# A change to a kernel

A Trainium2 kernel in raw Bass. Each change is traced through the code before it is run; then its result is given, and at the end why.

## The inputs

From the reference program:

~~~python
D_MODEL = 2048
BATCH = 1
SEQ = 512
DEPTH = 1
DEC_BATCH = 8
DEC_SEQ = 16
PAST_LEN = 256
CHUNK = 64
GLA_HEADS = 4
GLA_DK = D_MODEL // 2
GLA_DV = D_MODEL
GLA_DK_HEAD = GLA_DK // GLA_HEADS
GLA_DV_HEAD = GLA_DV // GLA_HEADS
GLA_GATE_RANK = 16
GLA_GATE_NORM = 16.0
CONV_CH = D_MODEL // 2
CONV_WIDTH = 31
PEER_HEADS = 8
PEER_NKEYS = 128
PEER_EXPERTS = PEER_NKEYS * PEER_NKEYS
PEER_DQ = 256
PEER_DQ_HALF = PEER_DQ // 2
PEER_TOPK = 16
PEER_BLOCK = 128
EPS = 1e-6
IN_WIDTHS = (GLA_DK, GLA_DK, GLA_DV, GLA_DV, GLA_GATE_RANK, 2 * CONV_CH, D_MODEL, D_MODEL)
D_IN = GLA_DK * 2 + GLA_DV * 2 + GLA_GATE_RANK + 2 * CONV_CH + 2 * D_MODEL
kernel_name = 'hybrid_gla_conformer_peer_stream_step'
_drawn_inputs = setup_inputs
def setup_inputs(seed: int = 0) -> dict:
    key = jax.random.key(seed)
    ks = jax.random.split(key, 32)
    D = D_MODEL
    L = DEPTH
    def nrm(k, shape, s):
        return jax.random.normal(k, shape, jnp.float32) * s
    return {
        'x_prompt': nrm(ks[0], (BATCH, SEQ, D), 1.0),
        'x_sample': nrm(ks[1], (DEC_BATCH, DEC_SEQ, D), 1.0),
        'state_gla': nrm(ks[2], (L, DEC_BATCH, GLA_HEADS, GLA_DK_HEAD, GLA_DV_HEAD), 0.1),
        'cache_conv': nrm(ks[3], (L, DEC_BATCH, CONV_WIDTH - 1, CONV_CH), 0.5),
        'c_prompt': nrm(ks[4], (BATCH, D), 1.0),
        'c_sample': nrm(ks[5], (DEC_BATCH, D), 1.0),
        'w_ada': nrm(ks[6], (L, D, 6 * D), 0.5 * D ** -0.5),
        'b_ada': nrm(ks[7], (L, 6 * D), 0.02),
        'g_pre_mix': 1.0 + nrm(ks[8], (L, D), 0.02),
        'g_post_mix': 1.0 + nrm(ks[9], (L, D), 0.02),
        'w_in': nrm(ks[10], (L, D, D_IN), D ** -0.5),
        'w_alpha_up': nrm(ks[11], (L, GLA_GATE_RANK, GLA_DK), GLA_GATE_RANK ** -0.5),
        'b_alpha': nrm(ks[12], (L, GLA_DK), 0.1),
        'g_gla_out': 1.0 + nrm(ks[13], (L, GLA_DV_HEAD), 0.02),
        'w_gla_o': nrm(ks[14], (L, GLA_DV, D), GLA_DV ** -0.5),
        'w_dw': nrm(ks[15], (L, CONV_WIDTH, CONV_CH), CONV_WIDTH ** -0.5),
        'b_dw': nrm(ks[16], (L, CONV_CH), 0.02),
        'g_conv_ln': 1.0 + nrm(ks[17], (L, CONV_CH), 0.02),
        'b_conv_ln': nrm(ks[18], (L, CONV_CH), 0.02),
        'w_conv_o': nrm(ks[19], (L, CONV_CH, D), CONV_CH ** -0.5),
        'w_out': nrm(ks[20], (L, D, D), D ** -0.5),
        'g_pre_ffn': 1.0 + nrm(ks[21], (L, D), 0.02),
        'g_post_ffn': 1.0 + nrm(ks[22], (L, D), 0.02),
        'w_pq': nrm(ks[23], (L, D, PEER_HEADS * PEER_DQ), D ** -0.5),
        'k_sub1': nrm(ks[24], (L, PEER_NKEYS, PEER_DQ_HALF), PEER_DQ_HALF ** -0.5),
        'k_sub2': nrm(ks[25], (L, PEER_NKEYS, PEER_DQ_HALF), PEER_DQ_HALF ** -0.5),
        'u_exp': nrm(ks[26], (L, PEER_EXPERTS, D), D ** -0.5),
        'v_exp': nrm(ks[27], (L, PEER_EXPERTS, D), 0.25),
    }
def setup_inputs(seed=0):
    import zlib
    import numpy as np
    out = dict(_drawn_inputs(seed))
    spreads = {}
    factors = {'g_gla_out': 2.719, 'b_conv_ln': 2.904, 'g_post_ffn': 8.0}
    for name, (base, spread) in spreads.items():
        noise = np.random.default_rng([zlib.crc32(name.encode()), seed]).standard_normal(out[name].shape)
        drawn = base * np.exp(spread * noise) if base else spread * noise
        out[name] = __import__('jax').numpy.asarray(drawn.astype(out[name].dtype))
    for name, factor in factors.items():
        out[name] = (out[name] * factor).astype(out[name].dtype)
    return out
~~~

## The kernel

This version passes the check below. Parts that the changes do not touch are left out, as marked.

~~~python
from contextlib import ExitStack, contextmanager
import numpy as np
import concourse.bass as bass
from concourse import mybir
F32 = mybir.dt.float32
F32R = mybir.dt.float32r
U32 = mybir.dt.uint32
ALU = mybir.AluOpType
ACT = mybir.ActivationFunctionType
AX = mybir.AxisListType
P = 128
D = 2048
NP_TOK = 512
STREAMS = 8
ST_TOK = 16
NTOK = NP_TOK + STREAMS * ST_TOK
TT = NTOK // P
TP = NP_TOK // P
KD = D // P
NSEQ = 1 + STREAMS
# ... lines 21 to 23 left out
DVH = 512
DK = HEADS * DKH
DV = HEADS * DVH
RANK = 16
CC = 1024
CT = CC // P
TAPS = 31
HIST = TAPS - 1
# ... lines 32 to 35 left out
EPS = 1e-6
GATE_NORM = 16.0
NCOL = 512
QK = 4
QPC = KD // QK
# ... lines 41 to 46 left out
K_ID, K_CUMP, K_RESTP, K_CUMS, K_RESTS, K_ONES, K_IOTA = (P * n for n in range(7))
K_INDP = 7 * P
K_INDS = K_INDP + 2
# ... lines 50 to 52 left out
DN = ND * P
GT = tuple(range(ND, TT))
UNIT = 1024
# ... lines 56 to 68 left out
    spread = np.zeros((NSEQ, NTOK), np.float32)
# ... lines 70 to 75 left out
        self.eng, self.sem, self.base, self.n = eng, sem, 0, 0
    def mark(self, ins):
        ins.then_inc(self.sem, 1)
        self.n += 1
        return ins
    def sync(self, back=0):
        self.eng.wait_ge(self.sem, self.base + (self.n - back))
    def enter(self, i, per):
        self.outer, self.before = (self.base, self.n), self.base + self.n
        self.base, self.n, self.per = i * per + self.before, 0, per
    def leave_step(self):
        assert self.n == self.per, (self.n, self.per)
    def leave(self, steps):
        self.base, self.n = self.before + steps * self.per, 0
# ... lines 90 to 93 left out
def _build(nc, a, stack):
    stage_sems = []
    def sem(name):
        stage_sems.append(nc.alloc_semaphore(name))
        return stage_sems[-1]
    @contextmanager
    def stage():
        before = len(stage_sems)
        with ExitStack() as st, nc.Block() as block:
            yield st, block
        nc.clear_and_free_semaphores(stage_sems[before:])
        del stage_sems[before:]
        nc.all_engine_barrier()
    def dram(name, shape, dt=F32):
        return nc.dram_tensor(name, shape, dt).ap()
# ... lines 109 to 114 stand in the diff
    d_u = dram("d_u", (NTOK, CC))
    d_o = dram("d_o", (NTOK, DV))
    d_mb, d_m, d_mix = (dram(n, (NTOK, D)) for n in ("d_mb", "d_m", "d_mix"))
    d_x2, d_h2, d_q = (dram(n, (NTOK, D)) for n in ("d_x2", "d_h2", "d_q"))
# ... lines 119 to 125 stand in the diff
    half = 4 * TT * KD * P
    act_hi = nc.alloc_sbuf_tensor_at("act_hi", [P, TT, KD, P], F32R, offset=area)
    act_lo = nc.alloc_sbuf_tensor_at("act_lo", [P, TT, KD, P], F32R, offset=area + half)
# ... lines 129 to 132 left out
    ps = stack.enter_context(nc.psum_tensor("ps", [P, 8, NCOL], F32))
    ident = kc[:, K_ID:K_ID + P]
# ... lines 135 to 138 left out
    acc_done = sem("acc_done")
    bank_free = sem("bank_free")
# ... lines 141 to 143 left out
    t_taken = sem("t_taken")
    t_hi = sem("t_hi")
    store_gate = sem("store_gate")
    links = {}
    def link(eng, name):
        if name not in links:
            links[name] = Link(eng, {"act": l_act, "dve": l_dve, "pool": l_pool}[name])
        links[name].eng = eng
        return links[name]
    def load_quarter(sp, c, q, src):
        sp.wait_ge(w_split, c * QPC + (q + 1))
        sp.dma_start(w_in_st[:, q], src).then_inc(w_landed[q], 16)
    def split_hi(act, c, q, sums):
        act.wait_ge(w_landed[q], c * 16 + 16)
        if q == 1:
            act.wait_ge(acc_done, sums)
        else:
            act.wait_ge(w_used, c * (QPC - 1) + max(q, 1))
        act.activation(w_hi[:, q % 2], w_in_st[:, q], ACT.Copy).then_inc(w_hi_done, 1)
    def split_lo(dve, c, q):
        dve.wait_ge(w_hi_done, c * QPC + (q + 1))
        dve.tensor_tensor(w_lo[:, q % 2], w_in_st[:, q], w_hi[:, q % 2].bitcast(F32),
                          ALU.subtract).then_inc(w_split, 1)
# ... lines 167 to 170 left out
    def multiply_chunk(pe, c, g, quarters=QPC, q0=0, between=None):
# ... lines 172 to 188 left out
    def rows(w, col, q):
        return w[q * QK * P:(q + 1) * QK * P, bass.ds(col, NCOL)].rearrange("(k p) n -> p k n", p=P)
    NA = 6 * D // NCOL
# ... lines 192 to 194 left out
    with stage() as (st, block):
# ... lines 196 to 199 left out
        mod = sb(st, "mod", [NSEQ, 6 * D])
        g9 = sb(st, "n1_g9", [NSEQ, D])
        mod_t = sb(st, "mod_t", [P, 2, KD, 10])
        nss = sb(st, "n1_ss", [P, 4, TT])
        s_c, s_b, s_csplit, s_modout = sem("s_c"), sem("s_b"), sem("s_csplit"), sem("s_modout")
        s_csig, mod_read = sem("s_csig"), sem("mod_read")
        s_g9, x_in = sem("n1_g9"), [sem(f"n1_x{t}") for t in range(TT)]
        x_squared, x_var, x_std, x_rstd, x_scaled = (
# ... lines 208 to 215 stand in the diff
        def _(sp):
            sp.dma_start(c_in[:], a["cT"]).then_inc(s_c, 16)
            for c in range(NA):
                for q in range(QPC):
                    load_quarter(sp, c, q, a["w_ada"][c * QPC + q])
            for q in range(QPC):
                load_quarter(sp, NA, q, rows(a["w_in"], C_Q, q))
        @block.gpsimd
        def _(pool):
            pool.dma_start(kc[:], a["consts"]).then_inc(s_const, 16)
            pool.dma_start(mod[:], a["b_ada"].broadcast_to([NSEQ, 6 * D])).then_inc(s_b, 16)
            for t in range(TT):
# ... lines 228 to 233 stand in the diff
                rows_k = x_t[:, TP, k].rearrange("p (j n) -> p j n", j=STREAMS)
                by_stream = [mod_t[:, m, k, 1:NSEQ].unsqueeze(2).broadcast_to([P, STREAMS, ST_TOK]) for m in range(2)]
# ... lines 236 to 244 stand in the diff
            act.wait_ge(s_c, 16)
            act.activation(c_sig[:], c_in[:], ACT.Sigmoid).then_inc(s_csig, 1)
# ... lines 247 to 274 left out
            for c in range(NA):
                for q in range(QPC):
                    split_hi(act, c, q, c + 1)
                extras(c)
            split_hi(act, NA, 0, 0)
# ... lines 280 to 285 stand in the diff
            lk.mark(dve.tensor_tensor(c_in[:], c_in[:], c_sig[:], ALU.mult))
            lk.sync()
            lk.mark(dve.tensor_copy(c_hi[:, :, 0:NSEQ], c_in[:]))
# ... lines 289 to 296 left out
            def extras(c):
# ... lines 298 to 303 left out
                if c == MT - 1:
                    dve.wait_ge(s_g9, 16)
                    dve.wait_ge(mod_read, 8)
                    dve.scalar_tensor_tensor(out=mod[:, D:2 * D], in0=mod[:, D:2 * D], scalar=1.0, in1=g9[:],
                                             op0=ALU.add, op1=ALU.mult).then_inc(gain_done, 1)
                if c == MT + 1:
                    dve.wait_ge(mt_ready, 1)
# ... lines 311 to 316 stand in the diff
            split_lo(dve, 0, 0)
            for c in range(NA):
                for q in range(1, QPC):
# ... lines 320 to 324 left out
        def _(pe):
# ... lines 326 to 330 left out
            for c in range(NA):
# ... lines 332 to 352 left out
                if c == MT:
                    pe.wait_ge(gain_done, 1)
                    for m in range(2 * KD):
# ... lines 356 to 361 stand in the diff
    t_count = [0]
    def transpose_group(pe, G, g, src):
        pe.wait_ge(t_taken, G + 1)
        for j in range(4):
            mm = pe.transpose(ps[:, 4 + g, j * P:(j + 1) * P], src[:, j * P:(j + 1) * P], ident)
        mm.then_inc(t_ready, 1)
    def take_hi(act, G, g, t):
        act.wait_ge(t_ready, G + 1)
        act.activation(act_hi[:, bass.ds(t, 1), 4 * g:4 * g + 4].rearrange("p o j n -> p (o j n)"),
                       ps[:, 4 + g], ACT.Copy).then_inc(t_hi, 1)
    def take_lo(dve, G, g, t):
        dve.wait_ge(t_hi, G + 1)
        dve.tensor_tensor(act_lo[:, bass.ds(t, 1), 4 * g:4 * g + 4].rearrange("p o j n -> p (o j n)"),
# ... lines 375 to 512 stand in the diff
    c_v0 = c_q0 + 2 * NHALF
    c_u0 = c_v0 + DV // NCOL
# ... lines 515 to 522 left out
    at = np.cumsum([0, NTOK, HIST + NP_TOK, STREAMS * (HIST + ST_TOK), NP_TOK, NTOK - NP_TOK, TAPS + 1]).tolist()
# ... lines 524 to 536 left out
        ob = sb(st, "ob", [P, TT, NCOL])
# ... lines 538 to 544 left out
        ob_free, kout_free = sem("ob_free"), sem("kout_free")
        s_ob = [sem(f"s_ob{t}") for t in range(TT)]
# ... lines 547 to 675 left out
        def take(act, g, outs, func, dst=None):
# ... lines 677 to 847 left out
        ob = sb(st, "ob4", [P, TT, NCOL])
        mean, rstd = xw[:, 0:NTOK], xw[:, NTOK:2 * NTOK]
        sq = xw[:, 2 * NTOK:4 * NTOK].rearrange("p (a n) -> p a n", a=2)
        s_lnp, s_sum, s_mean, s_cent, s_sq, s_var = (sem("c4_" + n) for n in ("lnp", "sum", "mean", "cent", "sq", "var"))
        s_std, s_norm, s_silu, s_yhi, s_ylo, s_vs = (sem("c4_" + n) for n in ("std", "norm", "silu", "yhi", "ylo", "vs"))
        ob_free, s_gate = sem("c4_obfree"), sem("c4_gate")
        s_ob = [sem(f"c4_ob{t}") for t in range(TT)]
        s_cache = sem("s_cache")
        @block.sync
        def _(sp):
            sp.dma_start(lnp[:], a["lnp"]).then_inc(s_lnp, 16)
            with sp.Fori(0, N_CV) as i:
                for q in range(QPC):
                    load_quarter(sp, i + c_cv0, q, rows(a["w_conv_o"], i * (2 * NCOL) + q // 2 * NCOL, q % 2))
# ... lines 862 to 976 left out
    with stage() as (st, block):
        NS = 3
# ... lines 979 to 989 left out
        sq = sb(st, "sq", [P, DVH])
        ss = sb(st, "ss3", [P, TT, 4])
# ... lines 992 to 995 left out
        s_zero = sem("s_zero")
# ... lines 997 to 1173 left out
        def _(dve):
# ... lines 1175 to 1198 left out
            with dve.Fori(0, HEADS) as h:
                lk.enter(h, NU + TT)
                dve.wait_ge(s_dec, h * 16 + 16)
                for t in range(TT):
# ... lines 1203 to 1216 left out
                    dve.scalar_tensor_tensor(out=o_sb[:, t % NS], in0=ps[:, 2 + t % 2], scalar=ss[:, t, 3:4],
                                             in1=rt[:, t % NS], op0=ALU.mult, op1=ALU.mult).then_inc(post_done, 1)
                    if t == TP:
                        for j in range(STREAMS):
# ... lines 1221 to 1227 stand in the diff
            ob = sb(st, name + "_ob", [P, TT, NCOL])
            s_x = [sem(f"{name}_x{g}") for g in range(4)]
            ob_free, s_gate = sem(name + "_obfree"), sem(name + "_gate")
            s_ob = [sem(f"{name}_ob{t}") for t in range(TT)]
# ... lines 1232 to 1235 left out
            def _(sp):
                for q in range(QPC):
                    load_quarter(sp, c0, q, rows(weight, 0, q))
                if src is not None:
                    with sp.Fori(0, TT) as t:
                        for g in range(4):
                            sp.wait_ge(t_taken, t * 4 + (G0 + g + 1))
                            sp.dma_start(xt[:, g], src[bass.ds(t * P, P), g * NCOL:(g + 1) * NCOL]).then_inc(s_x[g], 16)
# ... lines 1244 to 1249 stand in the diff
                with pool.Fori(0, n_ch) as i:
                    for t in range(TT):
                        pool.wait_ge(bank_free, (i + g0) * TT + (TT + t + 1))
                        pool.sem_inc(store_gate, 1)
                        pool.dma_start(dst[t * P:(t + 1) * P, bass.ds(i * NCOL, NCOL)], ob[:, t]).then_inc(s_ob[t], 16)
                    for t in range(TT):
                        pool.wait_ge(s_ob[t], i * 16 + 16)
                        pool.sem_inc(ob_free, 1)
            @block.tensor
            def _(pe):
                if src is not None:
                    with pe.Fori(0, TT) as t:
                        for g in range(4):
                            pe.wait_ge(s_x[g], t * 16 + 16)
                            transpose_group(pe, t * 4 + (G0 + g), g, xt[:, g])
                    pe.wait_ge(t_taken, G0 + 4 * TT + 4)
                with pe.Fori(0, n_ch) as i:
                    multiply_chunk(pe, i + c0, i + g0)
            @block.scalar
            def _(act):
# ... lines 1270 to 1276 left out
                def step(i, last):
                    for q in range(1, QPC):
                        split_hi(act, i + c0, q, (i + g0) * TT + acc_base)
                        if q == 1 and gated:
                            act.wait_ge(bank_free, (i + g0) * TT + TT)
                            for t in range(TT):
# ... lines 1283 to 1289 stand in the diff
                            act.wait_ge(acc_done, (i + g0) * TT + (acc_base + t + 1))
                            act.wait_ge(ob_free, i * TT + (t + 1))
                            act.activation(ob[:, t], ps[:, t], ACT.Copy).then_inc(bank_free, 1)
# ... lines 1293 to 1296 left out
            def _(dve):
                lk = link(dve, "dve")
                split_lo(dve, c0, 0)
                if src is not None:
                    with dve.Fori(0, TT) as t:
                        for g in range(4):
                            take_lo(dve, t * 4 + (G0 + g), g, t)
# ... lines 1304 to 1310 stand in the diff
                        for t in range(TT):
                            dve.wait_ge(acc_done, (i + g0) * TT + (acc_base + t + 1))
                            dve.wait_ge(ob_free, i * TT + (t + 1))
# ... lines 1314 to 1316 left out
                with dve.Fori(0, n_ch - 1) as i:
# ... lines 1318 to 1320 left out
                    if gated:
                        lk.leave_step()
# ... lines 1323 to 1337 stand in the diff
    put_all = sb(stack, "put_all", [P, TT * SLOTS], U32)
    lk = link(None, "dve")
    route(nc, a, stage, sem, sb, kc, ps, (idx_all, wt_all, put_all), d_q, d_mod, d_post, d_wT, lk)
# ... lines 1341 to 1346 left out
def route(nc, a, stage, sem, sb, kc, ps, route_sb, d_q, d_mod, d_post, d_wT, lk):
    idx_all, wt_all, put_all = route_sb
    ident = kc[:, K_ID:K_ID + P]
    NH = 2 * PH
    with stage() as (st, block):
# ... lines 1352 to 1368 left out
        s_q, s_keys, q_turned, q_taken = sem("r_q"), sem("r_keys"), sem("r_turned"), sem("r_taken")
        q_free = sem("r_qfree")
# ... lines 1371 to 1381 stand in the diff
            pool.wait_ge(s_clear, 16 * NZ)
            pool.wait_ge(route_done, 1)
            for s in range(SLOTS):
                if s % TOPK == 0 and s > 0:
                    pool.wait_ge(s_put, 16 * s)
                put_weights(pool, d_wT, put_all, wt_all, s, s_put)
            pool.wait_ge(s_put, 16 * SLOTS)
# ... lines 1389 to 1406 stand in the diff
            with pe.Fori(0, TT) as t:
                pe.wait_ge(s_q, t * 16 + 16)
# ... lines 1409 to 1439 left out
        def _(dve):
            lk.eng = dve
# ... lines 1442 to 1449 stand in the diff
            def top16(n, values, best, where):
                for r in range(2):
                    eight = slice(8 * r, 8 * r + 8)
# ... lines 1453 to 1517 left out
def experts(nc, a, stage, sem, sb, ps, route_sb, act_hi, act_lo, area, d_post, d_wT, d_g, d_x2, d_h2):
    idx_all, wt_all, put_all = route_sb
    half = 4 * TT * KD * P
    spare = 4 * ND * KD * P
    NG = len(GT)
    NS = NG * SLOTS
# ... lines 1524 to 1547 left out
        ss = sb(st, "x_ss", [P, TT, 4])
# ... lines 1549 to 1559 left out
        s_put = sem("x_put")
        x_in = [sem(f"x_x{t}") for t in range(TT)]
        p_in = [sem(f"x_p{g}") for g in range(2)]
        s_ss, s_ms, s_sd, s_rs, s_f, y_done, s_y = (sem("x_" + n) for n in ("ss", "ms", "sd", "rs", "f", "y", "out"))
# ... lines 1564 to 1802 left out
    k, spread = constants()
# ... lines 1804 to 1850 left out
~~~

## The check

Each version is built for the chip and then run in the instruction-level simulator with its race detector on. The run must end, and the outputs must be finite and agree with the reference within bounds. A version can fail by a data race, a semaphore race, a deadlock, NaN or inf, wrong values, a read of memory that it has not written, or a refusal by the build. The simulator fills memory that was never written with NaN and refuses most reads of bytes that still belong to an earlier tile. The race detector takes semaphore waits and drains, with what follows from them, as order. Queue order serves between TensorE's matmuls and transposes, except in the row-tile case below; on another engine it does not order a compute instruction's write after an earlier compute instruction's read, whatever the distance. It also counts as data races, when nothing orders them, two engines on one PSUM bank and 32-partition quadrant, reads included; two matmuls from different row tiles of one tiling mode into one bank and quadrant; and two Pool instructions in which different Q7 cores both read or both write the same 16 partitions, the cores being counted from each operand's start partition. A wait on an engine's compute instruction covers its earlier compute instructions. Most reads of SBUF or PSUM bytes last written under another tensor's name are refused, padding included.

## Change 1, to the kernel above

~~~diff
--- before.py
+++ after.py
@@ -109,6 +109,7 @@
     def sb(st, name, shape, dt=F32):
         return st.enter_context(nc.sbuf_tensor(name, shape, dt))
     d_mod = dram("d_mod", (NSEQ, 6 * D))
+    d_mod2t = dram("d_mod2t", (P, 2 * KD * 10))
     d_qin, d_kin, d_kout = (dram(n, (NTOK, DK)) for n in ("d_qin", "d_kin", "d_kout"))
     d_v, d_r = dram("d_v", (NTOK, DV)), dram("d_r", (NTOK, DV))
     d_gates = dram("d_gates", (NTOK, 2 * D))
@@ -119,7 +120,7 @@
     d_decay = dram("d_decay", (P, DK // P, 2 * TP + STREAMS))
     d_wT = dram("d_wT", (NKEY, P, DN))
     d_g = dram("d_g", (NKEY, P, DN))
-    d_post = dram("d_post", (NSEQ, D))
+    d_post = d_mod[:, 5 * D:6 * D]
     kc = sb(stack, "kc", [P, K_END])
     area = -(-nc.sbuf_base // 32) * 32
     sb(stack, "act_area", [P, 2 * TT * KD * P])
@@ -208,8 +209,9 @@
             sem("n1_" + n) for n in ("squared", "var", "std", "rstd", "scaled"))
         xt_ready, xt_taken = sem("n1_turned"), sem("n1_taken")
         gain_done, mt_ready, mt_taken = sem("n1_gain"), sem("n1_mtready"), sem("n1_mttaken")
+        m2_ready, m2_taken, m2_clear = sem("n2_mtready"), sem("n2_mttaken"), sem("n2_mtclear")
         h_prompt, h_sample, h_hi = sem("n1_prompt"), sem("n1_sample"), sem("n1_hi")
-        SCALE0, TURN0, MT, AFF0 = 7, 8, 10, 14
+        SCALE0, TURN0, MT, AFF0, POST1, SCALE2 = 7, 8, 10, 14, 12, 20
         def affine_ks(c):
             return range(2 * (c - AFF0), 2 * (c - AFF0) + 2) if AFF0 <= c < AFF0 + KD // 2 else ()
         @block.sync
@@ -228,6 +230,8 @@
                 pool.dma_start(x_rows[:, t], a["x"][t * P:(t + 1) * P, :]).then_inc(x_in[t], 16)
             pool.dma_start(g9[:], a["g_pre_mix"].broadcast_to([NSEQ, D])).then_inc(s_g9, 16)
             pool.wait_ge(s_const, 16)
+            pool.wait_ge(gain_done, 1)
+            pool.dma_start(g9[:], a["g_post_mix"].broadcast_to([NSEQ, D])).then_inc(s_g9, 16)
             pool.wait_ge(mt_taken, 1)
             pool.wait_ge(xt_taken, GROUPS)
             for k in range(KD):
@@ -236,9 +240,14 @@
                 pool.tensor_tensor(rows_k, rows_k, by_stream[1], ALU.mult).then_inc(h_sample, 1)
                 pool.wait_ge(h_sample, 2 * k + 1)
                 pool.tensor_tensor(rows_k, rows_k, by_stream[0], ALU.add).then_inc(h_sample, 1)
-            pool.wait_ge(mod_read, NA)
+            for n, name in ((1, "g_pre_ffn"), (2, "g_post_ffn")):
+                pool.wait_ge(gain_done, n + 1)
+                pool.dma_start(g9[:], a[name].broadcast_to([NSEQ, D])).then_inc(s_g9, 16)
+            pool.wait_ge(m2_taken, 1)
+            pool.dma_start(d_mod2t, mod_t[:].rearrange("p m k s -> p (m k s)")).then_inc(s_modout, 16)
+            pool.wait_ge(gain_done, 4)
             pool.dma_start(d_mod, mod[:]).then_inc(s_modout, 16)
-            pool.wait_ge(s_modout, 16)
+            pool.wait_ge(s_modout, 32)
         @block.scalar
         def _(act):
             act.sem_inc(w_split, QPC)
@@ -280,6 +289,7 @@
         @block.vector
         def _(dve):
             lk = link(dve, "dve")
+            dve.memset(ps[:, 3, 0:2 * KD * 10], 0.0).then_inc(m2_clear, 1)
             lk.mark(dve.memset(c_hi[:].bitcast(F32), 0.0))
             lk.mark(dve.memset(c_lo[:].bitcast(F32), 0.0))
             dve.wait_ge(s_csig, 1)
@@ -311,6 +321,22 @@
                     dve.tensor_copy(mod_t[:].rearrange("p m k s -> p (m k) s")[:, :, 0:NSEQ],
                                     ps[:, 2, 0:2 * KD * 10].rearrange("p (m s) -> p m s", s=10)[:, :, 0:NSEQ]
                                     ).then_inc(mt_taken, 1)
+                if c == POST1 or c == NA - 1:
+                    n, at = (1, 2 * D) if c == POST1 else (3, 5 * D)
+                    dve.wait_ge(s_g9, 16 * (n + 1))
+                    dve.wait_ge(mod_read, c + 1)
+                    dve.tensor_tensor(mod[:, at:at + D], mod[:, at:at + D], g9[:], ALU.mult).then_inc(gain_done, 1)
+                if c == SCALE2:
+                    dve.wait_ge(s_g9, 48)
+                    dve.wait_ge(mod_read, c + 1)
+                    dve.scalar_tensor_tensor(out=mod[:, 4 * D:5 * D], in0=mod[:, 4 * D:5 * D], scalar=1.0, in1=g9[:],
+                                             op0=ALU.add, op1=ALU.mult).then_inc(gain_done, 1)
+                if c == NA - 1:
+                    dve.wait_ge(m2_ready, 1)
+                    dve.wait_ge(h_prompt, KD)
+                    dve.wait_ge(h_sample, 2 * KD)
+                    dve.tensor_copy(mod_t[:].rearrange("p m k s -> p (m k s)"), ps[:, 3, 0:2 * KD * 10]
+                                    ).then_inc(m2_taken, 1)
                 for k in affine_ks(c - 1):
                     dve.wait_ge(h_hi, k + 1)
                     dve.tensor_tensor(act_lo[:, :, k], x_t[:, :, k], act_hi[:, :, k].bitcast(F32), ALU.subtract)
@@ -356,6 +382,13 @@
                         mm = pe.transpose(ps[:, 2, 10 * m:10 * m + NSEQ], mod[:, m * P:(m + 1) * P],
                                           kc[0:NSEQ, K_ID:K_ID + NSEQ])
                     mm.then_inc(mt_ready, 1)
+                if c == SCALE2 + 1:
+                    pe.wait_ge(gain_done, 3)
+                    pe.wait_ge(m2_clear, 1)
+                    for m in range(2 * KD):
+                        mm = pe.transpose(ps[:, 3, 10 * m:10 * m + NSEQ], mod[:, 3 * D + m * P:3 * D + (m + 1) * P],
+                                          kc[0:NSEQ, K_ID:K_ID + NSEQ])
+                    mm.then_inc(m2_ready, 1)
     chunks = NA
     sums = 0
     acc_base = 1 + NA
@@ -375,138 +408,6 @@
                           ps[:, 4 + g],
                           act_hi[:, bass.ds(t, 1), 4 * g:4 * g + 4].rearrange("p o j n -> p (o j n)").bitcast(F32),
                           ALU.subtract).then_inc(t_taken, 1)
-    def norm_stage(name, src, col_shift, col_scale, g_row, G0, credit, residual=None):
-        with stage() as (st, block):
-            xt = sb(st, name + "_x", [P, D])
-            ht = sb(st, name + "_h", [P, D])
-            gain = sb(st, name + "_gain", [NSEQ, D])
-            shift = sb(st, name + "_shift", [NSEQ, D])
-            g9 = ht[0:NSEQ]
-            rowsel = sb(st, name + "_rowsel", [NSEQ, P])
-            ss = sb(st, name + "_ss", [P, 8])
-            if residual is not None:
-                post = sb(st, name + "_post", [NSEQ, D])
-                xr = sb(st, name + "_xr", [P, D])
-                gp = xt[0:NSEQ]
-                s_xr, s_mss, s_mvar, s_mstd, s_x2, s_kept, xr_free = (
-                    sem(name + n) for n in ("_xr", "_mss", "_mvar", "_mstd", "_x2", "_kept", "_xrfree"))
-            s_mod, s_x = sem(name + "_mod"), sem(name + "_x")
-            s_gain, s_ss, s_var, s_std = (sem(name + n) for n in ("_gain", "_ss", "_var", "_std"))
-            e_ready = sem(name + "_eready")
-            h_ready = sem(name + "_hready")
-            n_e = 8 if residual is None else 12
-            @block.sync
-            def _(sp):
-                sp.dma_start(gain[:], d_mod[:, col_scale:col_scale + D]).then_inc(s_mod, 16)
-                sp.dma_start(shift[:], d_mod[:, col_shift:col_shift + D]).then_inc(s_mod, 16)
-                sp.dma_start(g9, g_row.broadcast_to([NSEQ, D])).then_inc(s_mod, 16)
-                if residual is not None:
-                    sp.dma_start(post[:], d_mod[:, 2 * D:3 * D]).then_inc(s_mod, 16)
-                    sp.dma_start(gp, a["g_post_mix"].broadcast_to([NSEQ, D])).then_inc(s_mod, 16)
-                    sp.wait_ge(s_gain, 2)
-                with sp.Fori(0, TT) as t:
-                    if residual is None:
-                        sp.wait_ge(h_ready, t * 4 + 2)
-                    else:
-                        sp.wait_ge(xr_free, t + 1)
-                        sp.dma_start(xr[:], residual[bass.ds(t * P, P), :]).then_inc(s_xr, 16)
-                    sp.dma_start(xt[:], src[bass.ds(t * P, P), :]).then_inc(s_x, 16)
-                    sp.dma_start(rowsel[:], a["spread"][:, bass.ds(t * P, P)]).then_inc(s_x, 16)
-            @block.scalar
-            def _(act):
-                if credit:
-                    act.sem_inc(t_taken, 4)
-                act.sem_inc(h_ready, 2)
-                act.wait_ge(s_gain, 1 if residual is None else 2)
-                with act.Fori(0, TT) as t:
-                    act.wait_ge(s_x, t * 32 + 32)
-                    act.wait_ge(t_taken, t * 4 + (G0 + 4))
-                    if residual is not None:
-                        act.wait_ge(xr_free, t + 1)
-                        act.activation(ht[:], xt[:], ACT.Square, accum_out=ss[:, 4:5]).then_inc(s_mss, 1)
-                        act.wait_ge(s_mvar, t + 1)
-                        act.activation(ss[:, 6:7], ss[:, 5:6], ACT.Sqrt).then_inc(s_mstd, 1)
-                        act.wait_ge(s_x2, t * 4 + 4)
-                    act.activation(ht[:], xt[:], ACT.Square, accum_out=ss[:, 0:1]).then_inc(s_ss, 1)
-                    act.wait_ge(s_var, t + 1)
-                    act.activation(ss[:, 2:3], ss[:, 1:2], ACT.Sqrt).then_inc(s_std, 1)
-                    for g in range(4):
-                        take_hi(act, t * 4 + (G0 + g), g, t)
-            @block.vector
-            def _(dve):
-                lk = link(dve, "dve")
-                dve.wait_ge(s_mod, 48 if residual is None else 80)
-                dve.scalar_tensor_tensor(out=gain[:], in0=gain[:], scalar=1.0, in1=g9,
-                                         op0=ALU.add, op1=ALU.mult).then_inc(s_gain, 1)
-                if residual is not None:
-                    dve.tensor_tensor(post[:], post[:], gp, ALU.mult).then_inc(s_gain, 1)
-                with dve.Fori(0, TT) as t:
-                    lk.enter(t, 5 + (5 if residual is not None else 0))
-                    if residual is not None:
-                        dve.wait_ge(s_mss, t + 1)
-                        dve.tensor_scalar(ss[:, 5:6], ss[:, 4:5], 1.0 / D, EPS, ALU.mult, ALU.add).then_inc(s_mvar, 1)
-                        dve.wait_ge(s_mstd, t + 1)
-                        lk.mark(dve.reciprocal(ss[:, 7:8], ss[:, 6:7]))
-                        lk.sync()
-                        dve.wait_ge(s_xr, t * 16 + 16)
-                        for g in range(4):
-                            cols = slice(g * NCOL, (g + 1) * NCOL)
-                            dve.wait_ge(e_ready, t * n_e + (g + 1))
-                            lk.mark(dve.scalar_tensor_tensor(out=xt[:, cols], in0=xt[:, cols], scalar=ss[:, 7:8],
-                                                             in1=ps[:, g % 4], op0=ALU.mult, op1=ALU.mult))
-                            lk.sync()
-                            dve.tensor_tensor(xt[:, cols], xt[:, cols], xr[:, cols], ALU.add).then_inc(s_x2, 1)
-                        dve.wait_ge(s_x2, t * 4 + 4)
-                    dve.wait_ge(s_ss, t + 1)
-                    dve.tensor_scalar(ss[:, 1:2], ss[:, 0:1], 1.0 / D, EPS, ALU.mult, ALU.add).then_inc(s_var, 1)
-                    dve.wait_ge(s_std, t + 1)
-                    lk.mark(dve.reciprocal(ss[:, 3:4], ss[:, 2:3]))
-                    lk.sync()
-                    for g in range(4):
-                        cols = slice(g * NCOL, (g + 1) * NCOL)
-                        dve.wait_ge(e_ready, t * n_e + (n_e - 8 + 2 * g + 1))
-                        lk.mark(dve.scalar_tensor_tensor(out=ht[:, cols], in0=xt[:, cols], scalar=ss[:, 3:4],
-                                                         in1=ps[:, g % 2], op0=ALU.mult, op1=ALU.mult))
-                        dve.wait_ge(e_ready, t * n_e + (n_e - 8 + 2 * g + 2))
-                        lk.sync()
-                        dve.tensor_tensor(ht[:, cols], ht[:, cols], ps[:, 2 + g % 2], ALU.add).then_inc(h_ready, 1)
-                        if g > 0:
-                            take_lo(dve, t * 4 + (G0 + g - 1), g - 1, t)
-                    take_lo(dve, t * 4 + (G0 + 3), 3, t)
-                    lk.leave_step()
-                lk.leave(TT)
-            if residual is not None:
-                @block.gpsimd
-                def _(pool):
-                    pool.sem_inc(xr_free, 1)
-                    with pool.Fori(0, TT) as t:
-                        pool.wait_ge(s_x2, t * 4 + 4)
-                        pool.sem_inc(store_gate, 1)
-                        pool.dma_start(d_x2[bass.ds(t * P, P), :], xt[:]).then_inc(s_kept, 16)
-                        pool.wait_ge(h_ready, t * 4 + 6)
-                        pool.sem_inc(store_gate, 1)
-                        pool.dma_start(d_h2[bass.ds(t * P, P), :], ht[:]).then_inc(s_kept, 16)
-                        pool.wait_ge(s_kept, t * 32 + 32)
-                        pool.sem_inc(xr_free, 1)
-            @block.tensor
-            def _(pe):
-                pe.wait_ge(s_gain, 1 if residual is None else 2)
-                with pe.Fori(0, TT) as t:
-                    pe.wait_ge(s_x, t * 32 + 32)
-                    if residual is not None:
-                        pe.wait_ge(h_ready, t * 4 + 2)
-                        for g in range(4):
-                            pe.matmul(ps[:, g], rowsel[:], post[:, g * NCOL:(g + 1) * NCOL], start=True,
-                                      stop=True).then_inc(e_ready, 1)
-                        pe.wait_ge(s_x2, t * 4 + 4)
-                    for g in range(4):
-                        cols = slice(g * NCOL, (g + 1) * NCOL)
-                        pe.wait_ge(h_ready, t * 4 + (g + 1))
-                        pe.matmul(ps[:, g % 2], rowsel[:], gain[:, cols], start=True, stop=True).then_inc(e_ready, 1)
-                        pe.matmul(ps[:, 2 + g % 2], rowsel[:], shift[:, cols], start=True, stop=True).then_inc(e_ready, 1)
-                    for g in range(4):
-                        pe.wait_ge(h_ready, t * 4 + (g + 3))
-                        transpose_group(pe, t * 4 + (G0 + g), g, ht[:, g * NCOL:(g + 1) * NCOL])
     t_groups = 0
     NHALF = DK // NCOL
     c_q0 = NA
@@ -1221,7 +1122,7 @@
                             update(h, NCI + j)
                 lk.leave_step()
             lk.leave(HEADS)
-    def project_stage(name, weight, dst, c0, g0, src=None, G0=0, gated=False, credit=False):
+    def project_stage(name, weight, dst, c0, g0, src=None, G0=0, gated=False, credit=False, then=None):
         n_ch = D // NCOL
         with stage() as (st, block):
             xt = sb(st, name + "_x", [P, 4, NCOL])
@@ -1244,6 +1145,9 @@
                 with sp.Fori(1, n_ch) as i:
                     for q in range(QPC):
                         load_quarter(sp, i + c0, q, rows(weight, i * NCOL, q))
+                if then is not None:
+                    for q in range(QPC):
+                        load_quarter(sp, c0 + n_ch, q, rows(then, 0, q))
             @block.gpsimd
             def _(pool):
                 pool.sem_inc(ob_free, TT)
@@ -1283,7 +1187,7 @@
                                 tile = (slice(t * P, (t + 1) * P), bass.ds(i * NCOL, NCOL))
                                 act.dma_start(gt[:, t], d_gates[tile]).then_inc(s_gate, 16)
                                 act.dma_start(mt[:, t], d_mb[tile]).then_inc(s_gate, 16)
-                    if not last:
+                    if not last or then is not None:
                         split_hi(act, i + (c0 + 1), 0, acc_base)
                     if not gated:
                         for t in range(TT):
@@ -1304,7 +1208,7 @@
                 def step(i, last):
                     for q in range(1, QPC):
                         split_lo(dve, i + c0, q)
-                    if not last:
+                    if not last or then is not None:
                         split_lo(dve, i + (c0 + 1), 0)
                     if gated:
                         dve.wait_ge(s_gate, i * (32 * TT) + 32 * TT)
@@ -1323,15 +1227,241 @@
                 if gated:
                     lk.leave(n_ch - 1)
                 step(n_ch - 1, True)
+    def mid_stage(c_m, g_m, c_p, g_p, G0):
+        n_ch = D // NCOL
+        room = -(-nc.sbuf_base // 32) * 32
+        rows2 = nc.alloc_sbuf_tensor_at("n2_rows", [P, TT, D], F32, offset=area)
+        turned2 = nc.alloc_sbuf_tensor_at("n2_turned", [P, TT, KD, P], F32, offset=area + half)
+        with stage() as (st, block):
+            room = -(-nc.sbuf_base // 32) * 32
+            sb(st, "mid_room", [P, 6 * NCOL])
+            xt = nc.alloc_sbuf_tensor_at("mid_x", [P, 4, NCOL], F32, offset=room)
+            xres = nc.alloc_sbuf_tensor_at("mid_res", [P, D], F32, offset=room)
+            postc = nc.alloc_sbuf_tensor_at("mid_post", [P, 2, NCOL], F32, offset=room + 16 * NCOL)
+            ob = nc.alloc_sbuf_tensor_at("mid_ob", [P, TT, NCOL], F32, offset=room)
+            x2 = sb(st, "mid_x2", [P, TT, D])
+            m2t = sb(st, "mid_m2t", [P, 2, KD, 10])
+            grow = x2[:, 0]
+            sqs = sb(st, "mid_sqs", [P, TT, n_ch])
+            ns = sb(st, "mid_ns", [P, 8, TT])
+            s_x = [sem(f"mid_x{g}") for g in range(4)]
+            s_m2t, post_in, mo_sq = sem("mid_m2t"), sem("mid_postin"), sem("mid_mosq")
+            v1_sum, v1_var, v1_std, v1_rstd = (sem("mid_1" + n) for n in ("sum", "var", "std", "rstd"))
+            x_in, x2_done = sem("mid_xin"), sem("mid_x2done")
+            v2_sq, v2_var, v2_std, v2_rstd = (sem("mid_2" + n) for n in ("sq", "var", "std", "rstd"))
+            scaled, nt_ready, nt_taken = sem("mid_scaled"), sem("mid_ntready"), sem("mid_nttaken")
+            h_prompt, h_sample, h_hi, h_lo = (sem("mid_h" + n) for n in ("prompt", "sample", "hi", "lo"))
+            x2_kept, rows_in, rows_used, row_h, h_kept = (
+                sem("mid_" + n) for n in ("x2kept", "rowsin", "rowsused", "rowh", "hkept"))
+            ob_free, s_ob = sem("mid_obfree"), [sem(f"mid_ob{t}") for t in range(TT)]
+            def last_mo(t):
+                return (g_m + n_ch - 1) * TT + acc_base + t + 1
+            @block.sync
+            def _(sp):
+                for t in range(TT):
+                    for g in range(4):
+                        sp.wait_ge(t_taken, t * 4 + (G0 + g + 1))
+                        sp.dma_start(xt[:, g], d_m[t * P:(t + 1) * P, g * NCOL:(g + 1) * NCOL]).then_inc(s_x[g], 16)
+                    if t == 0:
+                        sp.dma_start(m2t[:].rearrange("p m k s -> p (m k s)"), d_mod2t).then_inc(s_m2t, 16)
+                for i in range(n_ch):
+                    if i > 0:
+                        for q in range(QPC):
+                            load_quarter(sp, c_m + i, q, rows(a["w_out"], i * NCOL, q))
+                        sp.wait_ge(bank_free, (g_m + i + 1) * TT)
+                    at = slice(2 * D + i * NCOL, 2 * D + (i + 1) * NCOL)
+                    sp.dma_start(postc[:, 0], d_mod[0:1, at].broadcast_to([P, NCOL])).then_inc(post_in, 16)
+                    for j in range(STREAMS):
+                        sp.dma_start(postc[j * ST_TOK:(j + 1) * ST_TOK, 1],
+                                     d_mod[1 + j:2 + j, at].broadcast_to([ST_TOK, NCOL])).then_inc(post_in, 16)
+                sp.wait_ge(t_taken, G0 + 4 * TT + 4)
+                sp.dma_start(xres[:], a["x"][0:P, :]).then_inc(x_in, 16)
+                for q in range(QPC):
+                    load_quarter(sp, c_p, q, rows(a["w_pq"], 0, q))
+                for t in range(1, TT):
+                    sp.wait_ge(x2_done, t)
+                    sp.dma_start(xres[:], a["x"][t * P:(t + 1) * P, :]).then_inc(x_in, 16)
+                for i in range(1, n_ch):
+                    for q in range(QPC):
+                        load_quarter(sp, c_p + i, q, rows(a["w_pq"], i * NCOL, q))
+            @block.gpsimd
+            def _(pool):
+                pool.sem_inc(ob_free, TT)
+                for t in range(TT):
+                    pool.wait_ge(x2_done, t + 1)
+                    pool.dma_start(d_x2[t * P:(t + 1) * P, :], x2[:, t]).then_inc(x2_kept, 16)
+                pool.wait_ge(s_m2t, 16)
+                pool.wait_ge(nt_taken, 4 * TT)
+                for k in range(KD):
+                    rows_k = turned2[:, TP, k].rearrange("p (j n) -> p j n", j=STREAMS)
+                    by_stream = [m2t[:, m, k, 1:NSEQ].unsqueeze(2).broadcast_to([P, STREAMS, ST_TOK]) for m in range(2)]
+                    pool.tensor_tensor(rows_k, rows_k, by_stream[1], ALU.mult).then_inc(h_sample, 1)
+                    pool.wait_ge(h_sample, 2 * k + 1)
+                    pool.tensor_tensor(rows_k, rows_k, by_stream[0], ALU.add).then_inc(h_sample, 1)
+                def row_load(n, kind, at):
+                    if kind == 0:
+                        pool.dma_start(grow, d_mod[0:1, at:at + D].broadcast_to([P, D])).then_inc(rows_in, 16)
+                        return n + 16
+                    for j in range(STREAMS):
+                        pool.dma_start(grow[j * ST_TOK:(j + 1) * ST_TOK],
+                                       d_mod[1 + j:2 + j, at:at + D].broadcast_to([ST_TOK, D])).then_inc(rows_in, 16)
+                    return n + 16 * STREAMS
+                pool.wait_ge(x2_kept, 16 * TT)
+                pool.wait_ge(scaled, TT)
+                for i, t in enumerate((TP - 1, TP)):
+                    for m, at in enumerate((4 * D, 3 * D)):
+                        pool.wait_ge(rows_used, 2 * i + m)
+                        row_load(0, i, at)
+                    pool.wait_ge(row_h, i + 1)
+                    pool.dma_start(d_h2[t * P:(t + 1) * P, :], x2[:, t]).then_inc(h_kept, 16)
+                for i in range(n_ch):
+                    for t in range(TT):
+                        pool.wait_ge(bank_free, (g_p + i) * TT + (TT + t + 1))
+                        pool.dma_start(d_q[t * P:(t + 1) * P, i * NCOL:(i + 1) * NCOL], ob[:, t]).then_inc(s_ob[t], 16)
+                    for t in range(TT):
+                        pool.wait_ge(s_ob[t], i * 16 + 16)
+                        pool.sem_inc(ob_free, 1)
+                pool.wait_ge(h_kept, 32)
+            @block.tensor
+            def _(pe):
+                for t in range(TT):
+                    for g in range(4):
+                        pe.wait_ge(s_x[g], t * 16 + 16)
+                        transpose_group(pe, t * 4 + (G0 + g), g, xt[:, g])
+                pe.wait_ge(t_taken, G0 + 4 * TT + 4)
+                for i in range(n_ch):
+                    multiply_chunk(pe, c_m + i, g_m + i)
+                for t in range(TT):
+                    pe.wait_ge(scaled, t + 1)
+                    for g in range(4):
+                        if t > 0:
+                            pe.wait_ge(nt_taken, 4 * (t - 1) + g + 1)
+                        for j in range(4):
+                            mm = pe.transpose(ps[:, 4 + g, j * P:(j + 1) * P],
+                                              rows2[:, t, (4 * g + j) * P:(4 * g + j + 1) * P], ident)
+                        mm.then_inc(nt_ready, 1)
+                def h_there(q):
+                    pe.wait_ge(h_lo, 4 * q + 4)
+                h_there(0)
+                multiply_chunk(pe, c_p, g_p, between=lambda q: h_there(min(q + 1, QPC - 1)))
+                for i in range(1, n_ch):
+                    multiply_chunk(pe, c_p + i, g_p + i)
+            @block.scalar
+            def _(act):
+                for t in range(TT):
+                    for g in range(4):
+                        take_hi(act, t * 4 + (G0 + g), g, t)
+                for i in range(n_ch):
+                    for q in range(1, QPC):
+                        split_hi(act, c_m + i, q, (g_m + i) * TT + acc_base)
+                    split_hi(act, c_m + i + 1, 0, acc_base)
+                    for t in range(TT):
+                        act.wait_ge(acc_done, (g_m + i) * TT + acc_base + t + 1)
+                        if i + t > 0:
+                            act.wait_ge(mo_sq, i * TT + t)
+                        act.activation(ps[:, 7], ps[:, t], ACT.Square, accum_out=sqs[:, t, i:i + 1]).then_inc(mo_sq, 1)
+                act.wait_ge(v1_var, 1)
+                act.activation(ns[:, 1], ns[:, 0], ACT.Sqrt).then_inc(v1_std, 1)
+                for t in range(TT):
+                    act.wait_ge(x2_done, t + 1)
+                    act.activation(turned2[:, t].rearrange("p k n -> p (k n)"), x2[:, t], ACT.Square,
+                                   accum_out=ns[:, 3, t:t + 1]).then_inc(v2_sq, 1)
+                act.wait_ge(v2_var, 1)
+                act.activation(ns[:, 5], ns[:, 4], ACT.Sqrt).then_inc(v2_std, 1)
+                act.wait_ge(v2_rstd, 1)
+                for t in range(TT):
+                    act.activation(rows2[:, t], x2[:, t], ACT.Copy, scale=ns[:, 6, t:t + 1]).then_inc(scaled, 1)
+                act.wait_ge(s_m2t, 16)
+                act.wait_ge(nt_taken, 4 * TT)
+                for k in range(KD):
+                    act.activation(turned2[:, 0:TP, k], turned2[:, 0:TP, k], ACT.Identity, scale=m2t[:, 1, k, 0:1],
+                                   bias=m2t[:, 0, k, 0:1]).then_inc(h_prompt, 1)
+                    if k > 0:
+                        act.wait_ge(h_prompt, k)
+                        act.wait_ge(h_sample, 2 * k)
+                        act.activation(act_hi[:, :, k - 1], turned2[:, :, k - 1], ACT.Copy).then_inc(h_hi, 1)
+                act.wait_ge(h_prompt, KD)
+                act.wait_ge(h_sample, 2 * KD)
+                act.activation(act_hi[:, :, KD - 1], turned2[:, :, KD - 1], ACT.Copy).then_inc(h_hi, 1)
+                for i in range(n_ch):
+                    for q in range(1, QPC):
+                        split_hi(act, c_p + i, q, (g_p + i) * TT + acc_base)
+                    if i < n_ch - 1:
+                        split_hi(act, c_p + i + 1, 0, acc_base)
+                    for t in range(TT):
+                        act.wait_ge(acc_done, (g_p + i) * TT + (acc_base + t + 1))
+                        act.wait_ge(ob_free, i * TT + (t + 1))
+                        act.activation(ob[:, t], ps[:, t], ACT.Copy).then_inc(bank_free, 1)
+            @block.vector
+            def _(dve):
+                lk = link(dve, "dve")
+                for t in range(TT):
+                    for g in range(4):
+                        take_lo(dve, t * 4 + (G0 + g), g, t)
+                for i in range(n_ch):
+                    for q in range(1, QPC):
+                        split_lo(dve, c_m + i, q)
+                    split_lo(dve, c_m + i + 1, 0)
+                    dve.wait_ge(post_in, (i + 1) * 16 * (1 + STREAMS))
+                    for t in range(TT):
+                        dve.wait_ge(acc_done, (g_m + i) * TT + (acc_base + t + 1))
+                        dve.wait_ge(mo_sq, i * TT + t + 1)
+                        dve.tensor_tensor(x2[:, t, i * NCOL:(i + 1) * NCOL], ps[:, t], postc[:, t // TP],
+                                          ALU.mult).then_inc(bank_free, 1)
+                dve.wait_ge(bank_free, (g_m + n_ch + 1) * TT)
+                dve.tensor_reduce(ns[:, 7], sqs[:], AX.X, ALU.add).then_inc(v1_sum, 1)
+                dve.wait_ge(v1_sum, 1)
+                dve.tensor_scalar(ns[:, 0], ns[:, 7], 1.0 / D, EPS, ALU.mult, ALU.add).then_inc(v1_var, 1)
+                dve.wait_ge(v1_std, 1)
+                dve.reciprocal(ns[:, 2], ns[:, 1]).then_inc(v1_rstd, 1)
+                dve.wait_ge(v1_rstd, 1)
+                for t in range(TT):
+                    dve.wait_ge(x_in, 16 * t + 16)
+                    dve.scalar_tensor_tensor(out=x2[:, t], in0=x2[:, t], scalar=ns[:, 2, t:t + 1], in1=xres[:],
+                                             op0=ALU.mult, op1=ALU.add).then_inc(x2_done, 1)
+                dve.wait_ge(v2_sq, TT)
+                dve.tensor_scalar(ns[:, 4], ns[:, 3], 1.0 / D, EPS, ALU.mult, ALU.add).then_inc(v2_var, 1)
+                dve.wait_ge(v2_std, 1)
+                dve.reciprocal(ns[:, 6], ns[:, 5]).then_inc(v2_rstd, 1)
+                for t in range(TT):
+                    for g in range(4):
+                        dve.wait_ge(nt_ready, 4 * t + g + 1)
+                        if g == 0:
+                            dve.wait_ge(v2_sq, TT)
+                        dve.tensor_copy(turned2[:, t, 4 * g:4 * g + 4].rearrange("p k n -> p (k n)"),
+                                        ps[:, 4 + g]).then_inc(nt_taken, 1)
+                for k in range(KD):
+                    dve.wait_ge(h_hi, k + 1)
+                    dve.tensor_tensor(act_lo[:, :, k], turned2[:, :, k], act_hi[:, :, k].bitcast(F32),
+                                      ALU.subtract).then_inc(h_lo, 1)
+                def row_step(i, m):
+                    t = TP - 1 + i
+                    before = i * 32 + m * 16 if i == 0 else 32 + m * 16 * STREAMS
+                    dve.wait_ge(rows_in, before + (16 * STREAMS if i else 16))
+                    if m == 0:
+                        dve.wait_ge(x2_kept, 16 * TT)
+                        dve.wait_ge(scaled, TT)
+                        dve.scalar_tensor_tensor(out=x2[:, t], in0=x2[:, t], scalar=ns[:, 6, t:t + 1], in1=grow,
+                                                 op0=ALU.mult, op1=ALU.mult).then_inc(rows_used, 1)
+                    else:
+                        dve.wait_ge(rows_used, 2 * i + 1)
+                        dve.tensor_tensor(x2[:, t], x2[:, t], grow, ALU.add).then_inc(rows_used, 1)
+                        dve.wait_ge(rows_used, 2 * i + 2)
+                        dve.sem_inc(row_h, 1)
+                for i in range(n_ch):
+                    for q in range(1, QPC):
+                        split_lo(dve, c_p + i, q)
+                        if i == 0:
+                            row_step((q - 1) // 2, (q - 1) % 2)
+                    if i < n_ch - 1:
+                        split_lo(dve, c_p + i + 1, 0)
+                    if i == 0:
+                        row_step(1, 1)
     n_ch = D // NCOL
     c_o0, g_o0 = c_cv0 + N_CV, g_cv0 + 2 * N_CV
-    project_stage("yo", a["w_gla_o"], d_m, c_o0, g_o0, src=d_o, G0=t_groups, gated=True, credit=True)
+    project_stage("yo", a["w_gla_o"], d_m, c_o0, g_o0, src=d_o, G0=t_groups, gated=True, credit=True, then=a["w_out"])
     t_groups += 4 * TT
-    project_stage("mo", a["w_out"], d_mix, c_o0 + n_ch, g_o0 + n_ch, src=d_m, G0=t_groups)
-    t_groups += 4 * TT
-    norm_stage("n2", d_mix, 3 * D, 4 * D, a["g_pre_ffn"], t_groups, False, residual=a["x"])
-    t_groups += 4 * TT
-    project_stage("pq", a["w_pq"], d_q, c_o0 + 2 * n_ch, g_o0 + 2 * n_ch)
+    mid_stage(c_o0 + n_ch, g_o0 + n_ch, c_o0 + 2 * n_ch, g_o0 + 2 * n_ch, t_groups)
     main_scope.close()
     idx_all = sb(stack, "idx_all", [P, TT * SLOTS + TOPK], U32)
     wt_all = sb(stack, "wt_all", [P, TT * SLOTS])
@@ -1371,11 +1501,8 @@
         sc_ready, sc_copied, sc_free = sem("r_scready"), sem("r_sccopied"), sem("r_scfree")
         s_ex, s_exd = sem("r_ex"), sem("r_exd")
         gate = sem("r_gate")
-        post = sb(st, "f_post", [NSEQ, D])
-        gp = sb(st, "f_gp", [NSEQ, D])
         zero = sb(st, "zero", [P, 4096])
-        s_pmod, s_pdone, s_pout, s_zero, s_clear, s_put, route_done = (
-            sem("r_" + n) for n in ("pmod", "pdone", "pout", "zero", "clear", "put", "done"))
+        s_zero, s_clear, s_put, route_done = (sem("r_" + n) for n in ("zero", "clear", "put", "done"))
         NZ = DN * P // 4096
         @block.gpsimd
         def _(pool):
@@ -1389,18 +1516,13 @@
         @block.sync
         def _(sp):
             sp.dma_start(keys[:], a["keys"]).then_inc(s_keys, 16)
-            sp.dma_start(post[:], d_mod[:, 5 * D:6 * D]).then_inc(s_pmod, 16)
-            sp.dma_start(gp[:], a["g_post_ffn"].broadcast_to([NSEQ, D])).then_inc(s_pmod, 16)
             sp.wait_ge(s_zero, 1)
             flat = d_wT.rearrange("c p n -> c (p n)")
             for z in range(NZ):
                 sp.dma_start(flat[:, z * 4096:(z + 1) * 4096], zero[:]).then_inc(s_clear, 16)
-            sp.wait_ge(s_pdone, 1)
-            sp.dma_start(d_post, post[:]).then_inc(s_pout, 16)
             with sp.Fori(0, TT) as t:
                 sp.wait_ge(q_taken, t * 4 + 4)
                 sp.dma_start(qt[:], d_q[bass.ds(t * P, P), :].rearrange("p (j n) -> p j n", j=NH)).then_inc(s_q, 16)
-            sp.wait_ge(s_pout, 16)
         @block.tensor
         def _(pe):
             pe.wait_ge(s_keys, 16)
@@ -1442,8 +1564,6 @@
             dve.sem_inc(sc_free, 1)
             lk.mark(dve.memset(idx_all[:, TT * SLOTS:], 0))
             dve.memset(zero[:], 0.0).then_inc(s_zero, 1)
-            dve.wait_ge(s_pmod, 32)
-            dve.tensor_tensor(post[:], post[:], gp[:], ALU.mult).then_inc(s_pdone, 1)
             def settle():
                 lk.sync()
                 dve.sem_inc(gate, 1)
~~~

### Trace

1. The hunks in order.
- New DRAM `d_mod2t` of (128, 320). `d_post` becomes the view `d_mod[:, 5D:6D]`.
- First stage: semaphores `m2_ready`, `m2_taken`, `m2_clear`; constants POST1=12 and SCALE2=20; Pool reloads `g9` three times and stores `mod_t` and `mod`; DVE clears bank 3, applies three gains to `mod` in place and recopies `mod_t`; PE makes 32 transposes into bank 3.
- `norm_stage` is removed.
- `project_stage` gains `then`, a prefetch of the next weight.
- `mid_stage` is new. It replaces mo, n2 and pq, with aliases on `area`, `area + half` and a 12288-byte room.
- `route` loses its product for `d_post`.

2. Do the `g9` reloads and `gain_done` line up? The loads bring `s_g9` to 16, 32, 48 and 64. The second load waits `gain_done` 1, the third 2, the fourth 3. The DVE steps wait 32 at c=12, 48 at c=20 and 64 at c=23, and raise `gain_done` to 2, 3 and 4. Each reload follows the read of the row before it, and no two loads share the count while in flight. Before its third load Pool needs `mt_taken` (c=11), `xt_taken` and its own sample loop, none of which needs c=20. There is no cycle.

3. Are the `mod` columns complete when scaled? 2D:3D is chunks 8 to 11, and the wait is `mod_read` 13. 4D:5D is chunks 16 to 19, against 21. 5D:6D is chunks 20 to 23, against 24. The instruction that raises `mod_read` is left out. The old Pool wait for NA shows that all 24 arrive, but whether chunk c is read before `extras(c)` is not printed.

4. `mod_t` and bank 3. PE at c=21 waits `gain_done` 3 and reads 3D:5D, so m=0..15 is the shift and 16..31 the scale. Each transpose writes nine of ten columns, and the tenth comes from `dve.memset(ps[:, 3, 0:2 * KD * 10], 0.0)`, ordered by `m2_clear`. The copy waits `m2_ready`, `h_prompt` 16 and `h_sample` 32, so Act and Pool are done with the old `mod_t`. All 320 stored elements are written. Any other users of bank 3 in this stage would sit in left-out lines. The final store waits `gain_done` 4, which covers `mod_read` 24, and `s_modout` 32 closes both stores.

5. `then` in yo. SP loads chunk c_m after its loop, and `w_split` for quarter q needs the split of the last yo chunk's quarter q. Act and DVE split quarter 0 of c0+4=c_m in the last step. `mid_stage` starts splits at q=1 and SP loads from i=1, so nothing is loaded twice. Quarters 1 to 3 may still be in flight at the stage end, but their waits are on `w_landed`, which belongs to the outer scope.

6. Can the mo loop of SP deadlock? At i=1 SP loads c_m+1, quarter 3 of which needs the split of (c_m, 3), made by DVE at i=0 before its evacuation. SP then waits `bank_free` (g_m+2)*TT, meaning chunk g_m evacuated with the TT credit. DVE at i=0 needs c_m+1 quarter 0, loaded before that wait, and `post_in` 144, issued earlier. At i=3 Act needs c_p quarter 0. SP reaches it after `bank_free` (g_m+4)*TT (chunk g_m+2), the `t_taken` wait and an `xres` load that needs nothing more. The loop moves.

7. Room aliases. `xt` and `xres` take bytes 0..8191, `postc` 8192..12287 and `ob` 0..10239. `xres` is loaded after `t_taken` G0+24, so all of `xt` was transposed. `postc` for i is reloaded after DVE raised `bank_free` for i-1. `ob` is first written after `acc_done` of the first pq chunk, which PE starts after `h_lo`, hence after DVE's last reads of `postc` and `xres`.

8. PSUM in mo. Act squares bank t into bank 7, waiting on `mo_sq` for its previous write. DVE waits `mo_sq` i*5+t+1 before reading bank t, so the two never share it. Bank 7's last transpose was taken before PE started multiplying (`t_taken`). Only DVE frees the bank, after both reads. Later transposes into banks 4 to 7 wait `scaled`, which follows all of this.

9. Statistics. The reduction waits `bank_free` (g_m+5)*TT: after chunk g_m+3 the total is exactly that, credit included. `v1_sum`, `v1_var`, `v1_std`, `v1_rstd` each separate a read from its producer. `x2 = mo * post * rstd + x` matches the removed formula, since `d_mod` 2D:3D now carries `g_post_mix`. The order of arguments in `tensor_reduce(ns[:, 7], sqs[:], AX.X, ALU.add)` cannot be compared with another printed call.

10. `rows2` on `act_hi` and `turned2` on `act_lo`. The squares enter `turned2` after `x2_done`, so every mo matmul has ended. DVE's copies wait `v2_sq` 5. `act_hi[:, :, k]` is written after `nt_taken` 20, when every transpose of `rows2` is over. `act_lo[:, :, k]` covers exactly `turned2[:, :, k]`: one elementwise instruction reads and writes the same positions, after `h_hi` k+1. Does Act still need those bytes? No: the hi copy that raised `h_hi` was its last read. Other k slices keep the name `turned2`. PE waits `h_lo` 4q+4, if `between` runs after quarter q, whose body is left out.

11. Affine. At k=0 nothing is copied; at k=7 Act waits `h_prompt` 7 and `h_sample` 14 and copies slice 6; the tail waits 16 and 32. Scale and shift columns match step 4.

12. The h2 rows. `grow` is `x2[:, 0]`, loaded after `x2_kept` 80 and `scaled` 5. `rows_in` goes 16, 32, 160, 288; DVE computes 16, 32, 32+128=160, 160+128=288. Pool's waits on `rows_used` are 0, 1, 2, 3. The scalar `ns[:, 6]` is DVE's own result, reached through `v2_rstd`, Act and `scaled`. Only tiles 3 and 4 of `d_h2` are stored. That suffices if ND is 3, and ND's definition and the reads of `d_h2` are left out.

13. pq. `c_p = c_m + 4`, and Act's q0 splits, `ob_free` i*5+t+1 with credit 5 and `bank_free` (g_p+i)*5+5+t+1 agree with the old stage. DVE's `row_step` inside i=0 waits only on Pool, which waits on no pq bank before those loads. Pool ends on `s_ob` and `h_kept`.

14. Space. The new stage holds 12288+40960+1280+240=54768 bytes. The first stage already holds `mod` 49152, `g9` 8192 and `mod_t` 1280, 58624, more than that beside the same outer tensors.

15. Removed code. `s_pmod`, `s_pdone` and `s_pout` go with all their waits. 5D:6D of `d_mod` carries `g_post_ffn` already, so `d_post` has its product before any reader. `lk` is unused inside `mid_stage`, so its counts stay balanced.

16. Weighing. No printed line yields a failure. The riskiest access is the in-place `act_lo` over `turned2`, closed by `dve.wait_ge(h_hi, k + 1)`. What remains lies mostly in left-out lines, such as `mod_read` timing, bank 3, the body behind `between`, and ND. The forecast is a pass.

Verdict before the run: it passes the check (chance of passing: 80 in 100).

### Result

The version passed the check. It also gave the right result on a Trainium2 chip.

## Why change 1 passed

A near version failed with a data race:

~~~text
PsumBankConflict: PSUM bank conflict (core 0): Activation READ(ps) and the earlier DVE READ(ps) both use PSUM bank 0, partitions 0-31, and nothing orders them: the earlier instruction is DVE instruction #1164 and engine Activation is only synchronized with DVE instructions through #1162.
Prior Instruction I-11466 : DVE TensorTensor wait:S[acc_done]>=186 out=[dt.float32@mid_x2_set:[[10240, 128], [1, 512]]] in=[dt.float32@ps_set:[[4096, 128], [1, 512]], dt.float32@mid_post_8531_set:[[1024, 128], [1, 512]]] op=AluOpType.mult  update:S[mid_moout]++1
[cut]
~~~

From that version to this one (the hunks that bear on the fault; 5 others are left out):

~~~diff
--- before.py
+++ after.py
@@ -1406,9 +1406,8 @@
                     for t in range(TT):
                         dve.wait_ge(acc_done, (g_m + i) * TT + (acc_base + t + 1))
+                        dve.wait_ge(mo_sq, i * TT + t + 1)
                         dve.tensor_tensor(x2[:, t, i * NCOL:(i + 1) * NCOL], ps[:, t], postc[:, t // TP],
-                                          ALU.mult).then_inc(mo_out, 1)
-                        dve.wait_ge(mo_out, i * TT + t + 1)
-                        dve.wait_ge(mo_sq, i * TT + t + 1)
-                        dve.sem_inc(bank_free, 1)
+                                          ALU.mult).then_inc(bank_free, 1)
+                dve.wait_ge(bank_free, (g_m + n_ch + 1) * TT)
                 dve.tensor_reduce(ns[:, 7], sqs[:], AX.X, ALU.add).then_inc(v1_sum, 1)
                 dve.wait_ge(v1_sum, 1)
~~~

The fragile place is the `w_out` evacuation in `mid_stage`, where two engines read the same PSUM bank t. Act squares it (`act.activation(ps[:, 7], ps[:, t], ACT.Square, ...)`) and DVE multiplies it into `x2`. Both wait on the same `acc_done` count. Being two reads does not help: the Trainium skill's PSUM page has two engines in one bank and quadrant collide, "reads against reads included".

Here `dve.wait_ge(mo_sq, i * TT + t + 1)` stands before the `tensor_tensor`, so Act has finished with bank t when DVE opens it. Act returns to bank t only after a matmul refills it. That needs `bank_free`, which the multiply itself raises.

In the near version the same wait stood after the `tensor_tensor`, before `dve.sem_inc(bank_free, 1)`, and so did not guard the read of bank t. The message fits that: the DVE TensorTensor waits only for `S[acc_done]>=186`, updates `mid_moout`, and conflicts with an Activation read of bank 0. The message as cut prints no operands for the Activation read; Act's square is the only Activation read of bank 0 in the printed `w_out` loop.

The skill says such reads return mostly wrong data and raise `PSUM_COLLISION`. A chip run of the near version is not run; this version gave the right result on the chip.

The trace in hindsight. The forecast was right. Step 8 decided it: DVE waits `mo_sq` i*5+t+1 before reading bank t, and only DVE frees the bank after both reads. Step 9's total also holds: credit 5 plus (g_m+4)*5 equals (g_m+5)*5. One clause of step 13 is false, without bearing on the result: `row_step` does not wait only on Pool, since it also has `dve.wait_ge(scaled, TT)`, which Act raises, and waits on DVE's own `rows_used`. Act raises `scaled` before the pq chunks, so nothing can stall there. Step 16 called the `act_lo` over `turned2` access the riskiest, while the near version broke at the shared bank that step 8 had closed. Steps 3, 4, 10 and 12 left doubts on unprinted lines: when `mod_read` rises, other users of bank 3, the body behind `between`, and ND. Step 9 left the `tensor_reduce` argument order open. The pass settles them for this build.

To carry over. When a fused stage lets ScalarE and VectorE both read one PSUM bank of a matmul result, check that one engine's wait on the other stands before its read, not merely before the bank is released.
